# A change to a kernel

A Trainium2 kernel in raw Bass. Each change is traced through the code before it is run; then its result is given, and at the end why.

## The inputs

From the reference program:

~~~python
D_MODEL = 1024
BATCH = 1
SEQ = 256
DEPTH = 1
CHUNK = 64
Q_BLOCK = 128
SB_HEADS = 8
SB_HEAD_DIM = 64
SB_WIDTH = SB_HEADS * SB_HEAD_DIM
RW_HEADS = 8
RW_HEAD_DIM = 64
RW_WIDTH = RW_HEADS * RW_HEAD_DIM
W_LORA = 64
A_LORA = 64
G_LORA = 128
GN_EPS = RW_HEAD_DIM * 1e-5
N_BRANCH = 2
SB_COLS = 3 * SB_WIDTH
RW_COLS = 3 * RW_WIDTH + W_LORA + A_LORA + G_LORA
GATE_COLS = N_BRANCH * D_MODEL
IN_COLS = SB_COLS + RW_COLS + GATE_COLS
D_FF = ((8 * D_MODEL + 3 * 256 - 1) // (3 * 256)) * 256
RMS_EPS = 1e-6
MEM_LEN = 256
ATT_WIDTH = D_MODEL // 2
HEAD_DIM = 64
N_ATT_HEADS = ATT_WIDTH // HEAD_DIM
CONV_WIDTH = D_MODEL - ATT_WIDTH
CONV_K = 3
DILATED_PATTERNS = ((128, 1), (512, 4), (2048, 16))
N_MEM_HEADS = 4
MEM_HEAD_DIM = D_MODEL // N_MEM_HEADS
D_FF_2 = 4 * D_MODEL
NORM_EPS = 1e-6
NEG_INF = -1e30
IN_COLS_2 = 3 * ATT_WIDTH + 3 * CONV_WIDTH
_drawn_inputs = setup_inputs
def setup_inputs(seed=0):
    out = dict(first_inputs(seed))
    for name, value in second_inputs(seed + 1).items():
        if name != "x":
            out[name + "_2"] = value
    return out
def setup_inputs(seed=0):
    import zlib
    import numpy as np
    out = dict(_drawn_inputs(seed))
    spreads = {}
    factors = {'lnx_b': 4.558,
     'g_mix_2': 6.088,
     'g_attn_out_2': 8.0,
     'g_conv_out_2': 8.0,
     'g_xattn_2': 8.0,
     'g_mem_2': 8.0,
     'g_mlp_2': 7.439,
     'g_final_2': 2.725}
    for name, (base, spread) in spreads.items():
        noise = np.random.default_rng([zlib.crc32(name.encode()), seed]).standard_normal(out[name].shape)
        drawn = base * np.exp(spread * noise) if base else spread * noise
        out[name] = __import__('jax').numpy.asarray(drawn.astype(out[name].dtype))
    for name, factor in factors.items():
        out[name] = (out[name] * factor).astype(out[name].dtype)
    return out
~~~

## The kernel

This version passes the check below. Parts that the changes do not touch are left out, as marked.

~~~python
import concourse.bass as bass
from concourse import mybir
from contextlib import ExitStack
import numpy as np
P = 128
SEQ = 256
NT = SEQ // P
D = 1024
KD = D // P
HW = 512
NPAIR = HW // P
HD = 64
# ... lines 13 to 16 left out
DFF = ((8 * D + 3 * 256 - 1) // (3 * 256)) * 256
DFF2 = 4 * D
FF_CHUNKS = DFF // 256
# ... lines 20 to 33 left out
def shape_constants():
# ... lines 35 to 53 left out
    for m in (1, 2, 4, 8, 16, 32):
        two = (ci // (2 * m)) == (cj // (2 * m))
# ... lines 56 to 70 left out
def block_kernel(nc, A, out, dbg=None):
# ... lines 72 to 79 left out
    with ctx:
# ... lines 81 to 83 left out
        def sem(name):
            if name not in sems:
                sems[name] = ctx.enter_context(nc.semaphore(name))
            return sems[name]
# ... lines 88 to 94 left out
        XR = 85
        xres = at("xres", XR, [P, NT, D])
        A0 = 93
        xh = at("xh", A0, [P, KD, SEQ], f32r)
        xl = at("xl", A0 + 8, [P, KD, SEQ], f32r)
# ... lines 100 to 163 left out
        rs_mem, rs = rs2[:, 0], rs2[:, 1]
        dg["att"] = at("dg_att", W + 50, [P, NT, P])
        fa = [at(f"fa{i}", W + 0 + 2 * i, [P, 2 * SEQ]) for i in range(2)]
# ... lines 167 to 172 left out
        att = at("att", W + 12, [P, NT, HW])
        cv = at("cv", W + 16, [P, 3, NPAIR, SEQ])
        m2h = at("m2h", W + 28, [P, KD, SEQ], f32r)
        m2l = at("m2l", W + 36, [P, KD, SEQ], f32r)
# ... lines 177 to 181 left out
        memh = at("memh", W + 71, [P, KD, SEQ], f32r)
        meml = at("meml", W + 79, [P, KD, SEQ], f32r)
        mem = at("mem", W + 87, [P, NT, D])
        vm = at("vm", W + 87, [P, NT, D])
        qm = at("qm", W, [P, KD, SEQ])
        mp = [at(f"mp{i}", W + 8 + 4 * i, [P, NT, SEQ]) for i in range(2)]
        mq = [at(f"mq{i}", W + 10 + 4 * i, [P, NT, SEQ]) for i in range(2)]
        omh = at("omh", W + 16, [P, KD, SEQ], f32r)
        oml = at("oml", W + 24, [P, KD, SEQ], f32r)
# ... lines 191 to 203 left out
        def norm_sem(st, what):
            return sem("norm_" + what)
        def nth(st, what, n):
            return sum(EVENTS[what].get(o, 0) for o in ORDER[:ORDER.index(st)]) + n
        PS = ctx.enter_context(nc.psum_tensor("PS", [P, 8 * 512], f32))
        def bank(b):
            return PS[:, b * 512:(b + 1) * 512]
        def C(name):
            a, b = CCOL[name]
            return cst[:, a:b]
# ... lines 214 to 216 left out
        def par_col(name, i=0):
            c = PCOL[name] + i
            return par[:, c:c + 1]
# ... lines 220 to 234 left out
        def rows_unit(w, k0, k, c0=0, n=D):
# ... lines 236 to 245 left out
        U_O = [rows_unit(A["w_o"][0], 2 * i, 2) for i in range(4)]
        U_KM = [cols_unit(w_kv, 0)]
        U_F = {}
# ... lines 249 to 260 left out
        O2_TILE = (0, 2, 4, 6)
        U_O2 = [rows_unit(A["w_out_2"], k, 2) for k in O2_TILE]
        U_QM = [cols_unit(A["w_q_mem_2"], 256 * c) for c in range(4)]
        U_OM = [rows_unit(A["w_o_mem_2"], 2 * i, 2) for i in range(4)]
        U_M = {}
# ... lines 266 to 274 left out
        FF_BODY, FF_TURNS = 2, (FF_CHUNKS - 3) // 2
        FF2_BODY, FF2_TURNS = 6, (FF2_CHUNKS - 4) // 6
        FF_STEP, FF2_STEP = 3 * FF_BODY, 2 * FF2_BODY
        FF_FIRST, FF2_FIRST = U_F["g", 2], U_M["u", 2]
        VM_BANKS = (0, 1, 4, 5)
# ... lines 280 to 285 stand in the diff
                sp.dma_start(xres[:, t, :], A["x"][0, t * P:(t + 1) * P, :]).then_inc(sem(f"x_loaded{t}"), 16)
            def load(u, n=0, step=0, shift=0):
                s = u % RING
                src, width = units[u]
                src = src(shift * n)
                if u == 0:
                    for q in range(4):
                        sp.dma_start(raw[0][:, q * EARLY[0]:(q + 1) * EARLY[0]].rearrange("p (k n) -> p k n", n=width),
                                     src[:, 2 * q:2 * q + 2]).then_inc(sem(f"quarter{q}_loaded") if q < 3 else raw_loaded[0], 16)
# ... lines 295 to 297 left out
                sp.dma_start(raw[s][:].rearrange("p (k n) -> p k n", n=width), src).then_inc(raw_loaded[s], 16)
            for u in range(FF_FIRST):
# ... lines 300 to 307 left out
                if u == U_O[1]:
                    sp.wait_ge(sem("rwo"), NT)
                    sp.dma_start(mem[:], A["mem_2"][0].rearrange("(t p) n -> p t n", p=P)).then_inc(sem("mem_loaded"), 16)
                    sp.dma_start(xres[:], A["x"][0].rearrange("(t p) n -> p t n", p=P)).then_inc(sem("x_loaded0"), 16)
# ... lines 312 to 330 left out
        def _(pe):
            def mm(o, l, r, start, stop, **kw):
                return nc.tensor.matmul(o, l, r, start=start, stop=stop, **kw)
            def slot(h):
                return 4 * (h % 2) + h // 2
            def split(u, n, later=0):
                if u not in EARLY:
# ... lines 338 to 347 stand in the diff
                            part = k * n // EARLY[u] + 1
                            if between and part > 1:
                                between(part)
                            if part * EARLY[u] < UNIT:
                                pe.wait_ge(sem(f"part_split{u}"), part)
                            else:
                                pe.wait_ge(sem("unit_split"), u + 1)
                        if st:
                            pe.wait_ge(norm_sem(st, "xT"), nth(st, "xT", max(k + 1, 2)))
                        for f in range(n // P):
                            o = PS[:, b * 512 + f * SEQ:b * 512 + (f + 1) * SEQ]
                            fs = slice(f * P, (f + 1) * P)
                            mm(o, wh[:, k, fs], hi[:, k, :], k == 0 and f == 0, False, skip_group_check=True)
                            mm(o, wh[:, k, fs], lo[:, k, :], False, False, skip_group_check=True)
                            last = mm(o, wl[:, k, fs], hi[:, k, :], False, k == kt - 1, skip_group_check=True)
                    last.then_inc(sem("units_used"), 1)
                    return
# ... lines 365 to 372 stand in the diff
                        last = mm(o, wl[:, k, fs], hi[:, k, :], False, k == kt - 1)
# ... lines 374 to 380 stand in the diff
                nc_ = n // 512
                if end:
                    steps = [(k, t, c) for t in range(NT) for c in range(nc_) for k in range(kt)]
                else:
                    steps = [(k, t, c) for k in range(kt) for t in range(NT) for c in range(nc_)]
                for k, t, c in steps:
                    ts = slice(t * P, (t + 1) * P)
                    o = bank(b[t * nc_ + c] if isinstance(b, tuple) else b + t * nc_ + c)
                    ns = slice(c * 512, (c + 1) * 512)
                    mm(o, hi[:, k0 + k, ts], wh[:, k, ns], first and k == 0, False)
                    mm(o, hi[:, k0 + k, ts], wl[:, k, ns], False, False)
# ... lines 392 to 397 stand in the diff
                    pe.wait_ge(norm_sem(st, "dg"), nth(st, "dg", t + 1))
                    for f in range(nf):
                        last = mm(PS[:, b * 512 + f * SEQ + t * P:b * 512 + f * SEQ + (t + 1) * P],
# ... lines 401 to 419 stand in the diff
                for n, s_ in enumerate(sts):
                    for t in range(NT):
                        last = mm(PS[:, b * 512 + n * SEQ + t * P:b * 512 + n * SEQ + (t + 1) * P], one[:], dg[s_][:, t, :], True, True)
                last.then_inc(norm_sem(st, "row"), 1)
# ... lines 424 to 429 left out
            transpose_in("n1", xres, 4, lambda t, c: pe.wait_ge(sem(f"x_loaded{t}"), 16))
# ... lines 431 to 580 left out
            for p_ in range(NPAIR):
# ... lines 582 to 587 left out
                for e in range(2):
                    last = mm(PS[:, (4 + e) * 512 + SEQ:(4 + e) * 512 + 384], sk[half(e), p_, P:SEQ], sq[half(e), p_, P:SEQ], False, True,
                              skip_group_check=True)
# ... lines 591 to 606 left out
            def place(g):
                return g // 2, g % 2, (g // 2) ^ (g % 2)
# ... lines 609 to 616 left out
            def state_values(g):
                tt, c, x = place(g)
                for j in range(NPAIR):
                    for e in range(2):
                        o = (2 + g % 2) * 512 + j * HD
                        mm(PS[half(e), o:o + HD], kt_[half(c), tt, head(2 * j + e)], vt_[half(c), tt, head(2 * j + e)], j == 0, False,
                           skip_group_check=True)
# ... lines 624 to 644 left out
            def y_state(g):
                tt, c, x = place(g)
                pe.wait_ge(sem("y_values"), tt + 1)
                for j in range(NPAIR):
                    for e in range(2):
                        last = mm(y_at(tt, c, e, j), St[half(e), g, j, :], eP[half(e), j, g * CHUNK:(g + 1) * CHUNK], False, False,
                                  skip_group_check=True)
# ... lines 652 to 714 left out
            for i in range(2):
                pe.wait_ge(sem("merge_a"), i + 1)
                by_feature(U_RO[i], rwoh, rwol, 2 * i)
            for i, u in enumerate(U_O):
                pe.wait_ge(sem("merged"), i // 2 + 1)
                by_token(u, mh, ml, 2 * i, 4, i == 0, i == 3)
                if i == 1:
# ... lines 722 to 732 stand in the diff
                    if i == 0:
                        scale_row("n2", 4)
                    by_feature(U_F["u", i], xh, xl, 2 * (i % 2) + 1, None, None, later)
                if i:
                    pe.wait_ge(sem("ff_h"), i + FF_BODY * n)
                    by_token(U_F["d", i - 1], fh[(i - 1) % 2], fl[(i - 1) % 2], 0, 4, i == 1, i == FF_CHUNKS, later)
            ffn(0)
            ffn(1)
            with pe.Fori(0, FF_TURNS) as n:
                for k in range(FF_BODY):
# ... lines 743 to 756 stand in the diff
                pe.wait_ge(sem("d_p"), 2 * h + 2)
                if h < 2:
# ... lines 759 to 763 left out
                    last = nc.tensor.transpose(PS[:, b:b + P], dp[h % 2][:, c * P:(c + 1) * P], C("ident"))
# ... lines 765 to 804 left out
            for i, u in enumerate(U_O2):
                if i < 2:
                    pe.wait_ge(norm_sem("att", "xT"), nth("att", "xT", NPAIR))
                else:
                    pe.wait_ge(sem("conv_xT"), NPAIR)
# ... lines 810 to 822 stand in the diff
                    pe.wait_ge(sem("m_exp"), 2 * (h - 1))
                for t in range(NT):
# ... lines 825 to 835 left out
                        last = nc.tensor.transpose(PS[:, b:b + P], mp[h % 2][:, t, mt * P:(mt + 1) * P], C("ident"))
# ... lines 837 to 845 left out
                last.then_inc(sem("m_o"), 1)
            def memory_out(i):
# ... lines 848 to 854 stand in the diff
            logits(1)
            by_feature(U_QM[3], xh, xl, 1)
# ... lines 857 to 863 left out
            memory_out(0)
            outputs(2)
# ... lines 866 to 880 stand in the diff
            mlp(0)
            mlp(1)
# ... lines 883 to 902 left out
        def _(act):
            chain = [0]
            def A_(o, i, f, **kw):
                return nc.scalar.activation(o, i, f, **kw)
# ... lines 907 to 910 left out
            def hi(u, n=0, step=0):
# ... lines 912 to 914 left out
                if u >= RING:
                    act.wait_ge(sem("units_used"), u - RING + 1 + step * n)
                A_(whi[u % RING][:], raw[u % RING][:], ACT.Copy).then_inc(sem("hi_done"), 1)
            def after(u):
                hi(u + RING)
                act.wait_ge(sem("units_used"), u + 1)
            def deviation(st, src, ready, width=D):
                c = NORM[st]
                for t in range(NT):
                    ready(t)
                    A_(junk[:, 0:width], src(t), ACT.Square, accum_out=col(c + t)).then_inc(norm_sem(st, "sq"), 1)
                    act.wait_ge(norm_sem(st, "sq"), nth(st, "sq", t + 1))
                    A_(col(c + 2 + t), col(c + t), ACT.Sqrt, scale=1.0 / width, bias=col(EPS)).then_inc(norm_sem(st, "sd"), 1)
            def part_ready(base, u, t, c):
                if (t, c) == (NT - 1, 1):
                    act.wait_ge(sem("units_used"), u + 1)
                else:
                    act.wait_ge(sem("part_done"), base + 2 * t + c + 1)
            def deviation_halves(st, src, ready):
                c = NORM[st]
                for t in range(NT):
                    ready(t, 0)
                    A_(junk[:, 0:512], src(t, 0), ACT.Square, accum_out=col(c + t)).then_inc(norm_sem(st, "sq"), 1)
                    act.wait_ge(norm_sem(st, "sq"), nth(st, "sq", 2 * t + 1))
                    link(A_(col(SQ2 + t), col(c + t), ACT.Identity, scale=1.0 / D, bias=col(EPS)))
                    ready(t, 1)
                    A_(junk[:, 512:D], src(t, 1), ACT.Square, accum_out=col(c + 4 + t)).then_inc(norm_sem(st, "sq"), 1)
                    act.wait_ge(norm_sem(st, "sq"), nth(st, "sq", 2 * t + 2))
                    A_(col(c + 2 + t), col(c + 4 + t), ACT.Sqrt, scale=1.0 / D, bias=col(SQ2 + t)).then_inc(norm_sem(st, "sd"), 1)
            def squares(st, src, t):
                if t:
                    act.wait_ge(norm_sem(st, "sq"), nth(st, "sq", t))
                A_(junk[:], src, ACT.Square, accum_out=col(NORM[st] + t)).then_inc(norm_sem(st, "sq"), 1)
            def root(st):
                c = NORM[st]
                act.wait_ge(norm_sem(st, "sq"), nth(st, "sq", NT))
                A_(col(c + 2, NT), col(c, NT), ACT.Sqrt, scale=1.0 / D, bias=col(EPS)).then_inc(norm_sem(st, "sd"), 1)
# ... lines 952 to 961 stand in the diff
            nc.scalar.preload_act_table_set("sqrt_and_others")
            act.wait_ge(sem("eps_set"), 1)
            act.wait_ge(sem("par_loaded"), 16)
            def hi_part(u, q):
                w = EARLY[u]
                whole = (q + 1) * w == UNIT
# ... lines 968 to 974 stand in the diff
            for q in range(2):
                hi_part(1, q)
# ... lines 977 to 1008 left out
            A_(eX[:], sg[:], ACT.Exp, scale=-c0).then_inc(sem("decays"), 1)
# ... lines 1010 to 1013 left out
            act.wait_ge(norm_sem("n1", "dg"), nth("n1", "dg", 1))
            for t in range(NT):
                A_(sv[:, t, :], bank(2 + t), ACT.Copy, scale=col(NORM["n1"] + 4 + t)).then_inc(sem("sv_ready"), 1)
# ... lines 1017 to 1060 left out
            for j in range(2):
                A_(sboh[:, 2 * j:2 * j + 2, :], bank(6 + j).rearrange("p (f t) -> p f t", f=2), ACT.Copy).then_inc(sem("sbo_hi"), 1)
# ... lines 1063 to 1069 left out
            def y_round(tt):
                act.wait_ge(sem("y_done"), tt + 1)
                A_(rwoh[:, :, tt * P:(tt + 1) * P], yc[:, :, tt * P:(tt + 1) * P], ACT.Copy).then_inc(sem("rwo_hi"), 1)
# ... lines 1073 to 1092 left out
            for i, u in enumerate(U_RO):
                act.wait_ge(sem("merge_sum"), i + 1)
                A_(mh[:, 4 * i:4 * i + 4, :], gates[:, 4 * i:4 * i + 4, :], ACT.Copy).then_inc(sem("merged_hi"), 1)
                hi(u + RING)
            act.wait_ge(sem("mem_loaded"), 16)
            for t in range(NT):
                squares("mem", mem[:, t, :], t)
# ... lines 1100 to 1122 stand in the diff
            def ffn(i, n=0):
                later = FF_BODY * n
                hi(U_F["g", i] + RING, n, FF_STEP)
                act.wait_ge(sem("ff_gate"), i + 1 + later)
                A_(fa[i % 2][:], fa[i % 2][:], ACT.Silu).then_inc(sem("ff_silu"), 1)
                if i == FF_CHUNKS - 1:
                    nc.scalar.preload_act_table_set("sqrt_and_others")
                act.wait_ge(sem("ff_out"), i + 1 + later)
                if i >= 2:
                    act.wait_ge(sem("units_used"), U_F["d", i - 2] + 1 + FF_STEP * n)
                A_(fh[i % 2][:].rearrange("p f t -> p (f t)"), fb[i % 2][:], ACT.Copy).then_inc(sem("ff_hi"), 1)
# ... lines 1134 to 1139 left out
                for k in range(FF_BODY):
                    ffn(2 + k, n)
# ... lines 1142 to 1148 stand in the diff
            for u in U_QK2:
                hi(u + RING)
            hi(U_V2[0] + RING)
            after(U_V2[1])
            for t in range(NT):
                A_(v2[:, t, :], bank(2 + t), ACT.Copy, scale=col(NORM["n3"] + 4 + t)).then_inc(sem("v2_ready"), 1)
            for i in range(NH + 1):
# ... lines 1156 to 1165 left out
                if 1 <= i <= NH:
# ... lines 1167 to 1170 left out
                    A_(dq[h % 2][:], PS[:, (2 + h % 2) * 512:(2 + h % 2) * 512 + 384], ACT.Copy).then_inc(sem("d_q"), 1)
            hi(FILL2[NH - 1] + RING)
            nc.scalar.preload_act_table_set("sqrt_and_others")
            deviation("att", lambda t: att[:, t, :], lambda t: act.wait_ge(sem("att_raw"), t + 1), HW)
# ... lines 1175 to 1181 stand in the diff
            def values_evac(t):
                for c in range(2):
                    part_ready(PART_VM, U_VM[3], t, c)
                    A_(vm[:, t, c * 512:(c + 1) * 512], bank(VM_BANKS[2 * t + c]), ACT.Copy, scale=col(NORM["mem"] + 4 + t)) \
                        .then_inc(sem("vm_ready"), 1)
            values_evac(0)
            for j in range(NPAIR):
                act.wait_ge(sem("conv_n"), j + 1)
                A_(m2h[:, 4 + j, :], cv[:, 0, j, :], ACT.Copy).then_inc(sem("conv_hi"), 1)
            values_evac(1)
            hi(U_VM[2] + RING)
            hi(U_VM[3] + RING)
# ... lines 1194 to 1202 stand in the diff
                    act.wait_ge(sem("m_T"), h - 1)
                for t in range(NT):
                    A_(mp[h % 2][:, t, :], PS[:, (2 + h % 2) * 512 + t * SEQ:(2 + h % 2) * 512 + (t + 1) * SEQ], ACT.Exp,
                       bias=col(MMX + 2 * h + t), scale=256 ** -0.5, accum_out=col(MSUM + 2 * h + t)) \
                        .then_inc(sem("m_exp"), 1)
            def weights_evac(h):
# ... lines 1209 to 1211 left out
                A_(mq[h % 2][:].rearrange("p m t -> p (m t)"), bank(4 + h % 2), ACT.Copy).then_inc(sem("m_q"), 1)
# ... lines 1213 to 1230 left out
            hi(U_QM[3] + RING)
            nc.scalar.preload_act_table_set("sqrt_and_others")
            outputs_hi(2)
# ... lines 1234 to 1242 stand in the diff
                if i >= 2:
                    act.wait_ge(sem("units_used"), U_M["d", i - 2] + 1 + FF2_STEP * n)
                A_(fh[i % 2][:].rearrange("p f t -> p (f t)"), fa[i % 2][:], ACT.Square).then_inc(sem("mlp_hi"), 1)
                hi(U_M["u", i] + RING, n, FF2_STEP)
# ... lines 1247 to 1255 left out
            deviation_halves("fin", lambda t, h: xres[:, t, 512 * h:512 * h + 512],
                             lambda t, h: act.wait_ge(norm_sem("fin", "x"), nth("fin", "x", 2 * t + h + 1)))
        @block.vector
        def _(dve):
# ... lines 1260 to 1265 left out
            def lo(u, n=0, step=0):
# ... lines 1267 to 1271 left out
            def diagonal(st):
                c = NORM[st]
                for t in range(NT):
                    dve.wait_ge(norm_sem(st, "sd"), nth(st, "sd", t + 1))
                    link(V.reciprocal(col(c + 4 + t), col(c + 2 + t)))
                    V.tensor_scalar(dg[st][:, t, :], C("ident"), col(c + 4 + t), None, ALU.mult).then_inc(norm_sem(st, "dg"), 1)
            def inverse(st):
                c = NORM[st]
                dve.wait_ge(norm_sem(st, "sd"), nth(st, "sd", 1))
                link(V.reciprocal(col(c + 4, NT), col(c + 2, NT)))
                for t in range(NT):
                    last = V.tensor_scalar(dg[st][:, t, :], C("ident"), col(c + 4 + t), None, ALU.mult)
                last.then_inc(norm_sem(st, "dg"), 1)
            def spread(row):
# ... lines 1286 to 1295 stand in the diff
            V.memset(col(GEPS), HD * 1e-5).then_inc(sem("eps_set"), 1)
            dve.wait_ge(sem("ident_loaded"), 16)
            dve.wait_ge(sem("par_loaded"), 16)
            def lo_part(u, q):
                w = EARLY[u]
                whole = (q + 1) * w == UNIT
                p_ = slice(q * w, (q + 1) * w)
                dve.wait_ge(sem("hi_done" if whole else f"part_hi{u}"), u + 1 if whole else q + 1)
# ... lines 1304 to 1310 stand in the diff
            inverse("n1")
            for i in range(2):
# ... lines 1313 to 1316 left out
            dve.wait_ge(norm_sem("n1", "rs"), nth("n1", "rs", 1))
            for i, u in enumerate(U_RW):
                s = stg[i % 2]
                dve.wait_ge(sem("units_used"), u + 1)
                if i:
                    dve.wait_ge(sem("mixed"), i)
                V.tensor_tensor(s[:, :, 1:SEQ + 1], two(RW_BANK[i]), spread(rs1[:]), ALU.mult).then_inc(sem("out_evac"), 1)
# ... lines 1324 to 1360 left out
            def queries(i):
                dst = (sq, sk)[i // 2]
                dve.wait_ge(sem("units_used"), U_QK[i] + 1)
# ... lines 1364 to 1431 left out
                dve.wait_ge(sem("units_used"), U_G[i] + 1)
# ... lines 1433 to 1455 left out
            def place(g):
                return g // 2, g % 2, (g // 2) ^ (g % 2)
# ... lines 1458 to 1512 left out
            def gate(i, u, base):
                dve.wait_ge(sem("units_used"), u + 1)
# ... lines 1515 to 1523 left out
            for i, u in enumerate(U_RO):
# ... lines 1525 to 1529 left out
                                ALU.subtract).then_inc(sem("merged"), 1)
                lo(u + RING)
# ... lines 1532 to 1538 stand in the diff
                    dve.wait_ge(sem("units_used"), u + 1)
                else:
                    dve.wait_ge(sem("part_done"), base + 2 * t + c + 1)
            def post(st, gain, loaded, b, then):
# ... lines 1543 to 1545 left out
                for t in range(NT):
                    for c in range(2):
                        h = slice(512 * c, 512 * c + 512)
                        dve.wait_ge(norm_sem(st, "sq"), nth(st, "sq", 2 * t + c + 1))
                        V.tensor_tensor(tmp[:, t, h], bank(b + 2 * t + c), gain[:, h], ALU.mult).then_inc(norm_sem(st, "y"), 1)
                    dve.wait_ge(norm_sem(st, "sd"), nth(st, "sd", t + 1))
                    link(V.reciprocal(col(n + 4 + t), col(n + 2 + t)))
                    dve.wait_ge(norm_sem(st, "y"), nth(st, "y", 2 * t + 2))
# ... lines 1554 to 1557 left out
            def residual(base, u, b, then):
                for t in range(NT):
                    for c in range(2):
# ... lines 1561 to 1568 stand in the diff
                lo(u + RING)
                if u == U_O[3]:
                    lo(U_KM[0] + RING)
# ... lines 1572 to 1578 stand in the diff
                dve.wait_ge(sem("km_evac"), j + 1)
                link(V.tensor_tensor(km[:, 2 * j:2 * j + 2, :], km[:, 2 * j:2 * j + 2, :], spread(rs_mem), ALU.mult))
            dve.wait_ge(norm_sem("n2", "rs"), nth("n2", "rs", 1))
            def ffn(i, n=0):
                later = FF_BODY * n
                dve.wait_ge(sem("units_used"), U_F["g", i] + 1 + FF_STEP * n)
                if i >= 2:
                    dve.wait_ge(sem("ff_out"), i - 1 + later)
                V.tensor_tensor(pair(fa[i % 2]), two(2 * (i % 2)), spread(rs), ALU.mult).then_inc(sem("ff_gate"), 1)
                lo(U_F["g", i] + RING, n, FF_STEP)
                dve.wait_ge(sem("units_used"), U_F["u", i] + 1 + FF_STEP * n)
                if i >= 2:
                    dve.wait_ge(sem("ff_hi"), i - 1 + later)
                V.tensor_tensor(pair(fb[i % 2]), two(2 * (i % 2) + 1), spread(rs), ALU.mult).then_inc(sem("ff_up"), 1)
                dve.wait_ge(sem("ff_up"), i + 1 + later)
                dve.wait_ge(sem("ff_silu"), i + 1 + later)
                V.tensor_tensor(fb[i % 2][:], fa[i % 2][:], fb[i % 2][:], ALU.mult).then_inc(sem("ff_out"), 1)
                dve.wait_ge(sem("ff_hi"), i + 1 + later)
# ... lines 1597 to 1605 left out
                for k in range(FF_BODY):
                    ffn(2 + k, n)
# ... lines 1608 to 1614 stand in the diff
                dve.wait_ge(sem("units_used"), u + 1)
                V.tensor_tensor(dst[:, 2 * (i % 2):2 * (i % 2) + 2, :], two(i % 2), spread(rs), ALU.mult).then_inc(sem("out2_evac"), 1)
                lo(u + RING)
# ... lines 1618 to 1620 left out
            for i in range(NH):
# ... lines 1622 to 1635 left out
                dve.wait_ge(sem("units_used"), FILL2[i] + 1)
                dst = cv[:, i // 2, 2 * (i % 2):2 * (i % 2) + 2, :] if i < 6 else km[:, 2 * (i - 4):2 * (i - 4) + 2, :]
                V.tensor_tensor(dst, two(i % 2), spread(rs if i < 6 else rs_mem), ALU.mult).then_inc(sem("out2_evac"), 1)
# ... lines 1639 to 1654 left out
            for t in range(NT):
                V.tensor_tensor(att[:, t, :].rearrange("p (h e) -> p h e", h=NH), bank(6 + t).rearrange("p (h e) -> p h e", h=NH),
                                col(DRL + NH * t, NH).unsqueeze(2).broadcast_to([P, NH, HD]), ALU.mult).then_inc(sem("att_raw"), 1)
            tap(1)
# ... lines 1659 to 1665 stand in the diff
            link(V.reciprocal(crs[:], crs[:]))
            for j in range(NPAIR):
                V.scalar_tensor_tensor(out=cv[:, 0, j, :], in0=cv[:, 0, j, :], scalar=par_col("g_conv_out_2", j), in1=crs[:],
                                       op0=ALU.mult, op1=ALU.mult).then_inc(sem("conv_n"), 1)
            for j in range(NPAIR):
                dve.wait_ge(sem("conv_hi"), j + 1)
                V.tensor_tensor(m2l[:, 4 + j, :], cv[:, 0, j, :], m2h[:, 4 + j, :].bitcast(f32), ALU.subtract) \
                    .then_inc(sem("conv_xT"), 1)
            lo(U_VM[2] + RING)
            lo(U_VM[3] + RING)
# ... lines 1676 to 1685 stand in the diff
                link(V.tensor_reduce(out=col(MMX + 2 * h, 2), in_=bank(2 + h % 2).rearrange("p (t m) -> p t m", t=2), axis=AX.X,
                                     op=ALU.max, negate=True))
# ... lines 1688 to 1694 left out
            def outputs_rest(h):
                dve.wait_ge(sem("om_hi"), h + 1)
                V.tensor_tensor(oml[:, 2 * h:2 * h + 2, :], bank(6 + h % 2).rearrange("p (e t) -> p e t", e=2),
                                omh[:, 2 * h:2 * h + 2, :].bitcast(f32), ALU.subtract).then_inc(sem("om"), 2)
# ... lines 1699 to 1715 left out
            lo(U_QM[3] + RING)
            outputs_rest(2)
            outputs_rest(3)
# ... lines 1719 to 1732 stand in the diff
                    dve.wait_ge(sem("mlp_h"), i - 1 + later)
                V.tensor_tensor(fb[i % 2][:], fa[i % 2][:], fa[i % 2][:], ALU.mult).then_inc(sem("mlp_sq"), 1)
                dve.wait_ge(sem("mlp_sq"), i + 1 + later)
                dve.wait_ge(sem("mlp_hi"), i + 1 + later)
# ... lines 1737 to 1751 left out
            for t in range(NT):
                dve.wait_ge(norm_sem("fin", "sd"), nth("fin", "sd", t + 1))
# ... lines 1754 to 1760 left out
def kernel(**inputs):
# ... lines 1762 to 1771 left out
    for name, a in given.items():
        arrays[f"in_{name}_dram"] = a
        A[name] = nc.dram_tensor(f"in_{name}_dram", a.shape, _mybir.dt.from_np(a.dtype), kind="ExternalInput").ap()
# ... lines 1775 to 1778 left out
~~~

## The check

Each version is built for the chip and then run in the instruction-level simulator with its race detector on. The run must end, and the outputs must be finite and agree with the reference within bounds. A version can fail by a data race, a semaphore race, a deadlock, NaN or inf, wrong values, a read of memory that it has not written, or a refusal by the build. The simulator fills memory that was never written with NaN and refuses most reads of bytes that still belong to an earlier tile. The race detector takes semaphore waits and drains, with what follows from them, as order. Queue order serves between TensorE's matmuls and transposes, except in the row-tile case below; on another engine it does not order a compute instruction's write after an earlier compute instruction's read, whatever the distance. It also counts as data races, when nothing orders them, two engines on one PSUM bank and 32-partition quadrant, reads included; two matmuls from different row tiles of one tiling mode into one bank and quadrant; and two Pool instructions in which different Q7 cores both read or both write the same 16 partitions, the cores being counted from each operand's start partition. A wait on an engine's compute instruction covers its earlier compute instructions. Most reads of SBUF or PSUM bytes last written under another tensor's name are refused, padding included.

## Change 1, to the kernel above

~~~diff
--- before.py
+++ after.py
@@ -280,6 +280,16 @@
         RW_BANK = [(0, 1, 3)[i % 3] for i in range(len(U_RW))]
         EARLY = {0: UNIT // 4, 1: UNIT // 2}
         block = ctx.enter_context(nc.Block())
+        def from_bank(b):
+            return lambda f: (b + f // 2, f % 2)
+        def with_next(f):
+            return f // 2 * 2 + 1
+        def alone_last(f):
+            return (0, 1, 2, 3, 7, 6, 6, 7)[f]
+        def paired(f):
+            return (1, 2, 4, 5)[f // 2], f % 2
+        def alone(f):
+            return ((4, 0), (5, 0), (6, 0), (7, 0), (0, 0), (1, 0), (1, 1), (0, 1))[f]
         @block.sync
         def _(sp):
             for t in range(NT):
@@ -338,10 +348,26 @@
                     pe.wait_ge(sem("unit_split"), u + 1 + later)
                 return (whi[u % RING][:].rearrange("p (k n) -> p k n", n=n),
                         wlo[u % RING][:].rearrange("p (k n) -> p k n", n=n))
-            def by_feature(u, hi, lo, b, st=None, between=None, later=0):
+            def by_feature(u, hi, lo, b, st=None, between=None, later=0, amidst=None):
                 n = units[u][1]
                 kt = UNIT // n
                 wh, wl = split(u, n, later)
+                if st and u not in EARLY:
+                    for k in range(kt):
+                        pe.wait_ge(norm_sem(st, "hi"), nth(st, "hi", k + 1))
+                        for f in range(n // P):
+                            o = PS[:, b * 512 + f * SEQ:b * 512 + (f + 1) * SEQ]
+                            fs = slice(f * P, (f + 1) * P)
+                            mm(o, wh[:, k, fs], hi[:, k, :], k == 0 and f == 0, False, skip_group_check=True)
+                            mm(o, wl[:, k, fs], hi[:, k, :], False, False, skip_group_check=True)
+                        if between and k == 0:
+                            between(k)
+                        pe.wait_ge(norm_sem(st, "xT"), nth(st, "xT", k + 1))
+                        for f in range(n // P):
+                            o = PS[:, b * 512 + f * SEQ:b * 512 + (f + 1) * SEQ]
+                            last = mm(o, wh[:, k, f * P:(f + 1) * P], lo[:, k, :], False, k == kt - 1, skip_group_check=True)
+                    last.then_inc(sem("units_used"), 1)
+                    return
                 if u in EARLY:
                     for k in range(kt):
                         if k * n % EARLY[u] == 0:
@@ -365,8 +391,8 @@
                 for f in range(n // P):
                     o = PS[:, b * 512 + f * SEQ:b * 512 + (f + 1) * SEQ]
                     for k in range(kt):
-                        if st and f == 0:
-                            pe.wait_ge(norm_sem(st, "xT"), nth(st, "xT", max(k + 1, 2)))
+                        if amidst:
+                            amidst(f, k)
                         fs = slice(f * P, (f + 1) * P)
                         mm(o, wh[:, k, fs], hi[:, k, :], k == 0, False)
                         mm(o, wh[:, k, fs], lo[:, k, :], False, False)
@@ -374,7 +400,7 @@
                     if between and f < n // P - 1:
                         between(f)
                 last.then_inc(sem("units_used"), 1)
-            def by_token(u, hi, lo, k0, b, first, end, later=0):
+            def by_token(u, hi, lo, k0, b, first, end, later=0, between=None):
                 n = units[u][1]
                 kt = UNIT // n
                 wh, wl = split(u, n, later)
@@ -392,6 +418,8 @@
                     last = mm(o, lo[:, k0 + k, ts], wh[:, k, ns], False, end and k == kt - 1)
                     if end and k == kt - 1 and (t, c) != (NT - 1, nc_ - 1):
                         last.then_inc(sem("part_done"), 1)
+                        if between:
+                            between(t, c)
                 last.then_inc(sem("units_used"), 1)
             def transpose_scaled(st, src, nf, b):
                 for t in range(NT):
@@ -401,19 +429,46 @@
                                   src[:, t, f * P:(f + 1) * P], dg[st][:, t, :], True, True)
                         if t == NT - 1:
                             last.then_inc(norm_sem(st, "T"), 1)
-            def transpose_in(st, src, b, ready, filler=0):
+            def turn_in(st, src, t, f, place):
+                b, c = place(f)
+                o = b * 512 + c * SEQ + t * P
+                last = nc.tensor.transpose(PS[:, o:o + P], src[:, t, f * P:(f + 1) * P], C("ident"))
+                if t == NT - 1:
+                    last.then_inc(norm_sem(st, "T"), 1)
+            def transpose_in(st, src, b, ready):
                 for t in range(NT):
                     for f in range(KD):
                         if f % 4 == 0:
                             ready(t, f // 4)
-                        if filler and t == 0 and f == 6:
-                            pe.wait_ge(sem("km_evac"), filler)
-                        last = nc.tensor.transpose(PS[:, b * 512 + f * SEQ + t * P:b * 512 + f * SEQ + (t + 1) * P],
-                                                   src[:, t, f * P:(f + 1) * P], C("ident"))
-                        if t == NT - 1:
-                            last.then_inc(norm_sem(st, "T"), 1)
-            def residual_in(st, b, filler=0):
-                transpose_in(st, xres, b, lambda t, c: pe.wait_ge(norm_sem(st, "x"), nth(st, "x", 2 * t + c + 1)), filler)
+                        turn_in(st, src, t, f, lambda f: (b + f // 2, f % 2))
+            def row_ready(st, t, c):
+                pe.wait_ge(norm_sem(st, "x"), nth(st, "x", 2 * t + c + 1))
+            def keys_around(st, u):
+                def amidst(f, k):
+                    if f == 1 and k in (0, 4):
+                        for g in range(KD):
+                            if g % 4 == 0:
+                                row_ready(st, k // 4, g // 4)
+                            turn_in(st, xres, k // 4, g, paired)
+                by_feature(u, memh, meml, 3, amidst=amidst)
+            def early_rows(st):
+                def between(t, c):
+                    if (t, c) == (1, 0):
+                        row_ready(st, 0, 0)
+                        for g in (0, 1, 2, 3):
+                            turn_in(st, xres, 0, g, alone)
+                        row_ready(st, 0, 1)
+                        for g in (4, 5, 6, 7):
+                            turn_in(st, xres, 0, g, alone)
+                return between
+            def late_rows(st):
+                row_ready(st, 1, 0)
+                for g in (0, 1, 2, 3):
+                    turn_in(st, xres, 1, g, alone)
+            def last_rows(st):
+                row_ready(st, 1, 1)
+                for g in (4, 5, 6, 7):
+                    turn_in(st, xres, 1, g, alone)
             def scale_row(st, b):
                 pe.wait_ge(norm_sem(st, "dg"), nth(st, "dg", 1))
                 sts = ("mem", "n2") if st == "n2" else (st,)
@@ -722,11 +777,12 @@
                     pe.wait_ge(sem("merge_sum"), 2)
                     transpose_in("mem", mem, 0, lambda t, c: pe.wait_ge(sem("mem_loaded"), 16))
             pe.wait_ge(norm_sem("mem", "xT"), nth("mem", "xT", KD))
-            by_feature(U_KM[0], memh, meml, 3)
-            residual_in("n2", 0, 1)
+            keys_around("n2", U_KM[0])
             def ffn(i, n=0):
                 later = FF_STEP * n
                 if i < FF_CHUNKS:
+                    if i == 1:
+                        pe.wait_ge(sem("km_evac"), 1)
                     if i >= 2:
                         pe.wait_ge(sem("ff_out"), i - 1 + FF_BODY * n)
                     by_feature(U_F["g", i], xh, xl, 2 * (i % 2), None if i else "n2", None, later)
@@ -743,14 +799,14 @@
                     ffn(2 + k, n)
             for i in range(2 + FF_TURNS * FF_BODY, FF_CHUNKS + 1):
                 ffn(i)
-            by_feature(U_KM[1], memh, meml, 3)
-            residual_in("n3", 0, 2)
+            keys_around("n3", U_KM[1])
             for i, u in enumerate(U_QK2):
                 if i >= 2:
                     pe.wait_ge(sem("out2_evac"), i - 1)
                 by_feature(u, xh, xl, i % 2, None if i else "n3")
                 if i == 0:
                     scale_row("n3", 4)
+            pe.wait_ge(sem("km_evac"), 2)
             for i, u in enumerate(U_V2):
                 by_token(u, xh, xl, 4 * i, 2, i == 0, i == 1)
             def turn(h):
@@ -810,13 +866,14 @@
                 if i == 0:
                     pe.wait_ge(sem("vm_ready"), 2)
                     pe.wait_ge(sem("c_sd"), 1)
-                by_token(u, m2h, m2l, O2_TILE[i], 0, i == 0, i == 3)
-            pe.wait_ge(sem("vm_ready"), 4)
-            residual_in("n4", 4)
+                if i == 3:
+                    pe.wait_ge(sem("vm_ready"), 4)
+                by_token(u, m2h, m2l, O2_TILE[i], 0, i == 0, i == 3, 0, early_rows("n4") if i == 3 else None)
+            late_rows("n4")
             for i in range(2):
-                by_feature(U_QM[i], xh, xl, i, None if i else "n4")
+                by_feature(U_QM[i], xh, xl, i if i else 2, None if i else "n4", None if i else lambda k: last_rows("n4"))
                 if i == 0:
-                    scale_row("n4", 2)
+                    scale_row("n4", 3)
             def logits(h):
                 pe.wait_ge(sem("qm_evac"), h + 1)
                 if h >= 2:
@@ -848,7 +905,7 @@
                 if i == 0:
                     pe.wait_ge(sem("m_exp"), 2 * MEM_HEADS)
                 pe.wait_ge(sem("om"), 2 * (i + 1))
-                by_token(U_OM[i], omh, oml, 2 * i, 0, i == 0, i == 3)
+                by_token(U_OM[i], omh, oml, 2 * i, 0, i == 0, i == 3, 0, early_rows("n5") if i == 3 else None)
             logits(0)
             by_feature(U_QM[2], xh, xl, 0)
             weights_T(0)
@@ -866,15 +923,16 @@
             outputs(3)
             for i in range(1, MEM_HEADS):
                 memory_out(i)
-            residual_in("n5", 4)
+            late_rows("n5")
             def mlp(i, n=0):
                 later = FF2_STEP * n
                 if i < FF2_CHUNKS:
                     if i >= 2:
                         pe.wait_ge(sem("mlp_out"), i - 1 + FF2_BODY * n)
-                    by_feature(U_M["u", i], xh, xl, i % 2, None if i else "n5", None, later)
+                    by_feature(U_M["u", i], xh, xl, i % 2 if i else 2, None if i else "n5",
+                               None if i else lambda k: last_rows("n5"), later)
                     if i == 0:
-                        scale_row("n5", 2)
+                        scale_row("n5", 3)
                 if i:
                     pe.wait_ge(sem("mlp_h"), i + FF2_BODY * n)
                     by_token(U_M["d", i - 1], fh[(i - 1) % 2], fl[(i - 1) % 2], 0, 4, i == 1, i == FF2_CHUNKS, later)
@@ -952,10 +1010,11 @@
             def row_out(st, dst, b, n=SEQ):
                 act.wait_ge(norm_sem(st, "row"), nth(st, "row", 1))
                 A_(dst, PS[:, b * 512:b * 512 + n], ACT.Copy).then_inc(norm_sem(st, "rs"), 1)
-            def round_T(st, g, dst, f0, fs, b):
+            def round_T(st, g, dst, f0, fs, place, last_of):
                 for f in fs:
-                    act.wait_ge(norm_sem(st, "T"), nth(st, "T", f // 2 * 2 + 2))
-                    A_(dst[:, f0 + f, :], PS[:, b * 512 + f * SEQ:b * 512 + (f + 1) * SEQ], ACT.Copy, scale=par_col(g, f)) \
+                    act.wait_ge(norm_sem(st, "T"), nth(st, "T", last_of(f) + 1))
+                    b, c = place(f)
+                    A_(dst[:, f0 + f, :], PS[:, b * 512 + c * SEQ:b * 512 + (c + 1) * SEQ], ACT.Copy, scale=par_col(g, f)) \
                         .then_inc(norm_sem(st, "hi"), 1)
             act.dma_start(cst[:, 0:P], A["consts"][:, 0:P]).then_inc(sem("ident_loaded"), 16)
             act.dma_start(par[:], A["params"]).then_inc(sem("par_loaded"), 16)
@@ -968,7 +1027,7 @@
                 A_(whi[u][:, q * w:(q + 1) * w], raw[u][:, q * w:(q + 1) * w], ACT.Copy) \
                     .then_inc(sem("hi_done" if whole else f"part_hi{u}"), 1)
             for q in range(4):
-                round_T("n1", "norm_mix_pre", xh, 0, range(2 * q, 2 * q + 2), 4)
+                round_T("n1", "norm_mix_pre", xh, 0, range(2 * q, 2 * q + 2), from_bank(4), with_next)
                 act.wait_ge(sem(f"quarter{q}_loaded") if q < 3 else raw_loaded[0], 16)
                 hi_part(0, q)
             act.wait_ge(raw_loaded[1], 16)
@@ -1100,23 +1159,23 @@
             root("mem")
             for u in U_O[:2]:
                 hi(u + RING)
-            round_T("mem", "g_mem_2", memh, 0, range(KD), 0)
+            round_T("mem", "g_mem_2", memh, 0, range(KD), from_bank(0), with_next)
             hi(U_O[2] + RING)
             def post(st, base, u, b):
                 deviation_halves(st, lambda t, c: bank(b + 2 * t + c), lambda t, c: part_ready(base, u, t, c))
-            def pre(st, g, b, filler=0):
+            def pre(st, g, place, last_of, filler=0):
                 act.wait_ge(norm_sem(st, "x"), nth(st, "x", 2))
                 squares(st, xres[:, 0, :], 0)
+                round_T(st, g, xh, 0, range(KD), place, last_of)
+                act.wait_ge(norm_sem(st, "x"), nth(st, "x", 4))
+                squares(st, xres[:, 1, :], 1)
+                root(st)
                 if filler:
                     act.wait_ge(sem("units_used"), U_KM[filler - 1] + 1)
                     A_(km[:, 2 * filler - 2:2 * filler, :], bank(3).rearrange("p (f t) -> p f t", f=2), ACT.Copy) \
                         .then_inc(sem("km_evac"), 1)
-                round_T(st, g, xh, 0, range(KD), b)
-                act.wait_ge(norm_sem(st, "x"), nth(st, "x", 4))
-                squares(st, xres[:, 1, :], 1)
-                root(st)
             post("p1", PART_O, U_O[3], 4)
-            pre("n2", "norm_ffn_pre", 0, 1)
+            pre("n2", "norm_ffn_pre", paired, with_next, 1)
             hi(U_O[3] + RING)
             hi(U_KM[0] + RING)
             row_out("n2", rs2[:].rearrange("p n t -> p (n t)"), 4, 2 * SEQ)
@@ -1142,7 +1201,7 @@
             for i in range(2 + FF_TURNS * FF_BODY, FF_CHUNKS):
                 ffn(i)
             post("p2", PART_F, U_F["d", FF_CHUNKS - 1], 4)
-            pre("n3", "g_mix_2", 0, 2)
+            pre("n3", "g_mix_2", paired, with_next, 2)
             hi(U_F["d", FF_CHUNKS - 1] + RING)
             hi(U_KM[1] + RING)
             row_out("n3", rs, 4)
@@ -1175,7 +1234,7 @@
             hi(U_VM[0] + RING)
             act.wait_ge(sem("c_gated"), 1)
             A_(cv[:, 1], cv[:, 0], ACT.Square).then_inc(sem("c_sq"), 1)
-            round_T("att", "g_attn_out_2", m2h, 0, range(NPAIR), 6)
+            round_T("att", "g_attn_out_2", m2h, 0, range(NPAIR), from_bank(6), with_next)
             hi(U_VM[1] + RING)
             act.wait_ge(sem("c_ss"), 1)
             A_(crs[:], PS[:, 2 * 512:2 * 512 + SEQ], ACT.Sqrt, scale=1.0 / HW, bias=col(EPS)).then_inc(sem("c_sd"), 1)
@@ -1194,9 +1253,9 @@
             nc.scalar.preload_act_table_set("sqrt_and_others")
             for u in U_O2[:3]:
                 hi(u + RING)
-            pre("n4", "g_xattn_2", 4)
+            pre("n4", "g_xattn_2", alone, alone_last)
             hi(U_O2[3] + RING)
-            row_out("n4", rs, 2)
+            row_out("n4", rs, 3)
             def exponents(h):
                 act.wait_ge(sem("m_max"), h + 1)
                 if h >= 2:
@@ -1234,9 +1293,9 @@
             outputs_hi(3)
             for u in U_OM[:3]:
                 hi(u + RING)
-            pre("n5", "g_mlp_2", 4)
+            pre("n5", "g_mlp_2", alone, alone_last)
             hi(U_OM[3] + RING)
-            row_out("n5", rs, 2)
+            row_out("n5", rs, 3)
             def mlp(i, n=0):
                 later = FF2_BODY * n
                 act.wait_ge(sem("mlp_out"), i + 1 + later)
@@ -1286,10 +1345,11 @@
                 return row.unsqueeze(1).broadcast_to([P, 2, SEQ])
             def two(b):
                 return bank(b).rearrange("p (f t) -> p f t", f=2)
-            def rest_T(st, g, hi_, lo_, f0, fs, b):
+            def rest_T(st, g, hi_, lo_, f0, fs, place, last_of):
                 for f in fs:
-                    dve.wait_ge(norm_sem(st, "hi"), nth(st, "hi", f // 2 * 2 + 2))
-                    V.scalar_tensor_tensor(out=lo_[:, f0 + f, :], in0=PS[:, b * 512 + f * SEQ:b * 512 + (f + 1) * SEQ],
+                    dve.wait_ge(norm_sem(st, "hi"), nth(st, "hi", last_of(f) + 1))
+                    b, c = place(f)
+                    V.scalar_tensor_tensor(out=lo_[:, f0 + f, :], in0=PS[:, b * 512 + c * SEQ:b * 512 + (c + 1) * SEQ],
                                            scalar=par_col(g, f), in1=hi_[:, f0 + f, :].bitcast(f32),
                                            op0=ALU.mult, op1=ALU.subtract).then_inc(norm_sem(st, "xT"), 1)
             V.memset(col(EPS), 1e-6)
@@ -1304,7 +1364,7 @@
                 V.tensor_tensor(wlo[u][:, p_], raw[u][:, p_], whi[u][:, p_].bitcast(f32), ALU.subtract) \
                     .then_inc(sem("unit_split" if whole else f"part_split{u}"), 1)
             for q in range(4):
-                rest_T("n1", "norm_mix_pre", xh, xl, 0, range(2 * q, 2 * q + 2), 4)
+                rest_T("n1", "norm_mix_pre", xh, xl, 0, range(2 * q, 2 * q + 2), from_bank(4), with_next)
                 lo_part(0, q)
             for q in range(2):
                 lo_part(1, q)
@@ -1532,7 +1592,7 @@
             inverse("mem")
             for u in U_O[:2]:
                 lo(u + RING)
-            rest_T("mem", "g_mem_2", memh, meml, 0, range(KD), 0)
+            rest_T("mem", "g_mem_2", memh, meml, 0, range(KD), from_bank(0), with_next)
             lo(U_O[2] + RING)
             def part_ready(base, u, t, c):
                 if (t, c) == (NT - 1, 1):
@@ -1561,8 +1621,8 @@
                         h = slice(512 * c, 512 * c + 512)
                         part_ready(base, u, t, c)
                         V.tensor_tensor(xres[:, t, h], xres[:, t, h], bank(b + 2 * t + c), ALU.add).then_inc(norm_sem(then, "x"), 1)
-            def pre(st, g, b, u):
-                rest_T(st, g, xh, xl, 0, range(KD), b)
+            def pre(st, g, place, last_of, u):
+                rest_T(st, g, xh, xl, 0, range(KD), place, last_of)
                 inverse(st)
                 if u not in (U_F["d", FF_CHUNKS - 1], U_O[3]):
                     lo(u - 1 + RING)
@@ -1572,7 +1632,7 @@
                 if u == U_F["d", FF_CHUNKS - 1]:
                     lo(U_KM[1] + RING)
             post("p1", gmix, "gmix_loaded", 4, "n2")
-            pre("n2", "norm_ffn_pre", 0, U_O[3])
+            pre("n2", "norm_ffn_pre", paired, with_next, U_O[3])
             def pair(tile):
                 return tile[:].rearrange("p (f t) -> p f t", f=2)
             def key_scale(j):
@@ -1608,7 +1668,7 @@
             for i in range(2 + FF_TURNS * FF_BODY, FF_CHUNKS):
                 ffn(i)
             post("p2", gffn, "gffn_loaded", 4, "n3")
-            pre("n3", "g_mix_2", 0, U_F["d", FF_CHUNKS - 1])
+            pre("n3", "g_mix_2", paired, with_next, U_F["d", FF_CHUNKS - 1])
             dve.wait_ge(norm_sem("n3", "rs"), nth("n3", "rs", 1))
             for i, u in enumerate(U_QK2):
                 dst = (q2, k2)[i // 2]
@@ -1659,7 +1719,7 @@
             diagonal("att")
             tap(0)
             V.tensor_tensor(cv[:, 0], cv[:, 0], cv[:, 2], ALU.mult).then_inc(sem("c_gated"), 1)
-            rest_T("att", "g_attn_out_2", m2h, m2l, 0, range(NPAIR), 6)
+            rest_T("att", "g_attn_out_2", m2h, m2l, 0, range(NPAIR), from_bank(6), with_next)
             for u in U_VM[:2]:
                 lo(u + RING)
             dve.wait_ge(sem("c_sd"), 1)
@@ -1676,10 +1736,10 @@
             for u in U_O2[:2]:
                 lo(u + RING)
             residual(PART_O2, U_O2[3], 0, "n4")
-            pre("n4", "g_xattn_2", 4, U_O2[3])
+            pre("n4", "g_xattn_2", alone, alone_last, U_O2[3])
             def mem_queries(i):
                 dve.wait_ge(sem("units_used"), U_QM[i] + 1)
-                V.tensor_tensor(qm[:, 2 * i:2 * i + 2, :], two(i % 2), spread(rs), ALU.mult).then_inc(sem("qm_evac"), 1)
+                V.tensor_tensor(qm[:, 2 * i:2 * i + 2, :], two(i % 2 if i else 2), spread(rs), ALU.mult).then_inc(sem("qm_evac"), 1)
             dve.wait_ge(norm_sem("n4", "rs"), nth("n4", "rs", 1))
             def head_max(h):
                 dve.wait_ge(sem("m_z"), h + 1)
@@ -1719,14 +1779,14 @@
             for u in U_OM[:2]:
                 lo(u + RING)
             residual(PART_OM, U_OM[3], 0, "n5")
-            pre("n5", "g_mlp_2", 4, U_OM[3])
+            pre("n5", "g_mlp_2", alone, alone_last, U_OM[3])
             dve.wait_ge(norm_sem("n5", "rs"), nth("n5", "rs", 1))
             def mlp(i, n=0):
                 later = FF2_BODY * n
                 dve.wait_ge(sem("units_used"), U_M["u", i] + 1 + FF2_STEP * n)
                 if i >= 2:
                     dve.wait_ge(sem("mlp_sq"), i - 1 + later)
-                V.scalar_tensor_tensor(out=pair(fa[i % 2]), in0=two(i % 2), scalar=0.0, in1=spread(rs), op0=ALU.max, op1=ALU.mult) \
+                V.scalar_tensor_tensor(out=pair(fa[i % 2]), in0=two(i % 2 if i else 2), scalar=0.0, in1=spread(rs), op0=ALU.max, op1=ALU.mult) \
                     .then_inc(sem("mlp_out"), 1)
                 dve.wait_ge(sem("mlp_out"), i + 1 + later)
                 if i >= 2:
~~~

### Trace

1. The diff, in order.
 - Place maps: `paired` uses banks 1, 2, 4, 5, two features each. `alone` uses banks 4, 5, 6, 7 for f 0-3, then 0, 1, 1, 0 for f 4-7.
 - `by_feature`: a new path for `st` outside `EARLY` that waits "hi" then "xT" per k, and a new hook `amidst`. The old xT wait goes.
 - `by_token`: a hook `between` after each part but the last.
 - `transpose_in` loses its filler; new `turn_in`, `keys_around`, `early_rows`, `late_rows`, `last_rows`.
 - n2/n3: transposes move inside the U_KM product (bank 3); km_evac waits move to `ffn` i == 1 and before U_V2.
 - n4/n5: row 0 turns inside unit 3 of U_O2/U_OM; row 1 turns around U_QM[0] or U_M["u", 0], whose output moves to bank 2; `scale_row` moves from bank 2 to 3.
 - ACT: `round_T` takes a place map and `last_of`; in `pre` the km evacuation moves after `root`.
 - DVE: `rest_T` likewise; first `two()` reads move to bank 2.

2. n2, `keys_around`. U_KM[0] is 256 wide with kt = 8, accumulating in bank 3. At f = 1, k = 0, row 0 is transposed; at k = 4, row 1. Can these writes hit banks still being read? Banks 4 and 5 held row 0 of the U_O output. In `post`, DVE waits on `sq` before each multiply, so ACT's Square of that part has finished, and it waits `y` at 2t+2 before the lines leading to xres. Thus x >= 2 (awaited at g = 4, before bank 4 is written) implies banks 4 and 5 are read out. Banks 1, 2 and 3 held the mem transposes, and PE has waited `xT` of mem to KD. Banks 6 and 7, perhaps still holding row 1, are untouched. No conflict here.

3. Consumers in n2. T rises only on t = 1, so T = 2 means bank 1 is complete; ACT f = 0 waits `with_next(0) + 1` = 2. DVE f = 0 waits hi >= 2, after ACT has left bank 1. Middle trip f = 4: T >= 6, bank 4. Last, f = 7: T >= 8, bank 5. PE's transposes write only later banks meanwhile, and its matmuls bank 3 or bank 0. Closed.

4. PE then runs U_F["g", 0] in bank 0, free since mem. Its k loop waits hi k+1, then xT k+1, up to 8. After it, banks 1, 2, 4, 5 are all read, so `scale_row` in bank 4 and U_F["u", 0] in bank 1 are ordered. Bank 2 serves g at i = 1. Bank 3 serves u at i = 1, and `pe.wait_ge(sem("km_evac"), 1)` stands before both.

5. Does the moved evacuation make a cycle? ACT `pre` needs x 2, T 1..8, x 4, then its own sq, and only then units_used of U_KM. PE needs x 1..4 to finish U_KM. DVE's x comes from `post`, which needs from ACT only its `post`, already past. DVE `inverse` waits sd, issued before the km wait. No cycle. For n3, last-ffn output banks 0 and 1 were consumed before ff_h 11, which PE waited on; U_V2 uses banks 2 and 3 after km_evac 2 and after xT.

6. n4, `early_rows`. U_O2[3] runs parts (0,0), (0,1), (1,0), (1,1) in banks 0-3. The hook acts after (1,0). Row 0, f 0-3 go to banks 4-7 after x >= 1. Banks 4 and 5 held vm values; `vm_ready` 4 now stands before unit 3. Banks 6 and 7 held the att transposes, covered by the xT wait at i < 2. f 4-7 go to banks 0 and 1 after x >= 2, so DVE has added both from them. DVE may be reading bank 2 then, which PE does not write. Part (1,1) follows in bank 3.

7. Can PE wait for x inside unit 3 while DVE is held by that unit? Before `residual`, DVE runs `lo(u + RING)` for U_O2[:2], and ACT runs `hi` for U_O2[:3]. The hi lines wait units_used of at most U_O2[2] + 1, already counted when unit 3 runs. Parts 0 and 1 raise part_done before the hook. No deadlock.

8. `late_rows` waits x 3, so bank 2 is free, and turns row 1, f 0-3, giving T = 4. U_QM[0] starts in bank 2: split, hi >= 1, four matmuls, then `last_rows` waits x 4, turns f 4-7 into banks 0 and 1, T = 8. ACT f = 0 needs T >= 1 only, so hi 1 does arrive. The split needs U_QM[0]'s weights before DVE `rest_T` ends; if they came from the `lo(u - 1 + RING)` inside `pre`, this would hang. RING is in left-out lines. The printed addresses help: XR is 85 KiB, and a unit takes 2048 floats, 8 KiB in each of raw, whi and wlo, 24 KiB a slot. Three slots take 72 KiB, which leaves room for constants and is consistent with U_QM[0] being U_O2[1] + 3, whose lo precedes `residual`. The exact value stays unseen; nothing printed points to a smaller ring.

9. ACT and DVE under `alone_last` = (0,1,2,3,7,6,6,7). ACT f 0-3 wait T 1..4, one bank each. f = 4 waits T >= 8, so PE is finished with banks 0 and 1. DVE f = 1 waits hi >= 2 and reads bank 5 while ACT is at 6 or later. DVE f = 4 (bank 0, shared with f = 7) waits hi 8; later features follow with ACT finished. The Trainium skill makes any two engines on one bank and quadrant a collision, reads included; these counts prevent it.

10. Accumulation flags. In the new path only k == 0 and f == 0 has start, with both halves in one bank. The Trainium skill's PSUM page says first_mm clears bits of the whole 2 KiB bank and later flagless matmuls overwrite where clear. So f = 1 overwrites first, then adds. Transposes inside the group go to other banks: bank 3 against 1, 2, 4, 5, and bank 2 against 0, 1. The open sums survive.

11. Later banks in n4. `scale_row` in bank 3 follows x 4 and xT 8. `mem_queries(0)` reads bank 2, matching PE; i = 1, 2, 3 use 1, 0, 1 on both sides. logits(0) writes bank 2 after qm_evac 1, and logits(1) writes bank 3 after qm_evac, which follows the `rs` copied out of it.

12. n5: `om` 8 before U_OM[3] covers banks 6 and 7; the weights banks 4 and 5 were evacuated before the outputs used them, though that PE wait is left out. U_M["u", 0] is in bank 2 on PE and DVE; loop bodies use i >= 2, so parity banks 0 and 1, read out by xT 8. The down product's banks 4-7 are likewise free.

13. SBUF. xh and xl are rewritten after T, which covers all earlier PE reads (FILL2, U_QM[3]); memh is a separate region, so rounding n2 during U_KM is safe. Transposes read xres halves 0-511 and 512-1023 after the matching x. Positional arguments match the new signatures. No new name is read unwritten.

14. Weighing: the riskiest access is the row-0 transpose into banks 0 and 1 while the residual is still draining; `row_ready(st, 0, 1)` closes it. The remaining doubt is the unseen RING and left-out callers with `st`. The forecast is a pass.

Verdict before the run: it passes the check (chance of passing: 83 in 100).

### Result

The version passed the check. It also gave the right result on a Trainium2 chip.

## Why change 1 passed

A near version failed with a data race:

~~~text
PsumBankConflict: PSUM bank conflict (core 0): PE WRITE(PS) and the earlier DVE READ(PS) both use PSUM bank 3, partitions 0-31, and nothing orders them: the earlier instruction is DVE instruction #444 and engine PE is only synchronized with DVE instructions through #443.
Prior Instruction I-7740 : DVE TensorTensor wait:S[units_used]>=86 out=[dt.float32@xres_62_set+1536:[[2048, 128], [1, 512]]] in=[dt.float32@xres_62_set+1536:[[2048, 128], [1, 512]], dt.float32@PS_set+1536:[[4096, 128], [1, 512]]] op=AluOpType.add  update:S[norm_x]++1
[cut]
~~~

From that version to this one (the hunks that bear on the fault; 5 others are left out):

~~~diff
--- before.py
+++ after.py
@@ -873,7 +872,7 @@
             late_rows("n4")
             for i in range(2):
-                by_feature(U_QM[i], xh, xl, i if i else 3, None if i else "n4", None if i else lambda k: last_rows("n4"))
+                by_feature(U_QM[i], xh, xl, i if i else 2, None if i else "n4", None if i else lambda k: last_rows("n4"))
                 if i == 0:
-                    scale_row("n4", 2)
+                    scale_row("n4", 3)
             def logits(h):
                 pe.wait_ge(sem("qm_evac"), h + 1)
@@ -931,8 +930,8 @@
                     if i >= 2:
                         pe.wait_ge(sem("mlp_out"), i - 1 + FF2_BODY * n)
-                    by_feature(U_M["u", i], xh, xl, i % 2 if i else 3, None if i else "n5",
+                    by_feature(U_M["u", i], xh, xl, i % 2 if i else 2, None if i else "n5",
                                None if i else lambda k: last_rows("n5"), later)
                     if i == 0:
-                        scale_row("n5", 2)
+                        scale_row("n5", 3)
                 if i:
                     pe.wait_ge(sem("mlp_h"), i + FF2_BODY * n)
@@ -1741,5 +1740,5 @@
             def mem_queries(i):
                 dve.wait_ge(sem("units_used"), U_QM[i] + 1)
-                V.tensor_tensor(qm[:, 2 * i:2 * i + 2, :], two(i % 2 if i else 3), spread(rs), ALU.mult).then_inc(sem("qm_evac"), 1)
+                V.tensor_tensor(qm[:, 2 * i:2 * i + 2, :], two(i % 2 if i else 2), spread(rs), ALU.mult).then_inc(sem("qm_evac"), 1)
             dve.wait_ge(norm_sem("n4", "rs"), nth("n4", "rs", 1))
             def head_max(h):
@@ -1788,5 +1787,5 @@
                 if i >= 2:
                     dve.wait_ge(sem("mlp_sq"), i - 1 + later)
-                V.scalar_tensor_tensor(out=pair(fa[i % 2]), in0=two(i % 2 if i else 3), scalar=0.0, in1=spread(rs), op0=ALU.max, op1=ALU.mult) \
+                V.scalar_tensor_tensor(out=pair(fa[i % 2]), in0=two(i % 2 if i else 2), scalar=0.0, in1=spread(rs), op0=ALU.max, op1=ALU.mult) \
                     .then_inc(sem("mlp_out"), 1)
                 dve.wait_ge(sem("mlp_out"), i + 1 + later)
~~~

The easiest place to break is the first product of n4 and n5, which now starts before the residual has left all its banks. `late_rows` waits only for `x` 3, so DVE may still be adding part (1,1) out of bank 3. Part (1,0), in bank 2, is already read out. The product is safe because `i if i else 2` (for U_M, `i % 2 if i else 2`) puts it in bank 2, and DVE reads the same bank through `two(i % 2 if i else 2)`. Bank 3 is first rewritten by `scale_row(..., 3)`, which follows `last_rows` and its wait for `x` 4.

The near version had `i if i else 3` and `i % 2 if i else 3`. Its message names a PE write and DVE #444, an add from bank 3 into `xres` at offset 1536, which is t = 1, c = 1. PE was ordered only through #443, likely the add of part (1,0). The PE instruction is not printed; it is likely the first matmul of U_QM[0], since the printed wait on `units_used` for 86 fits `U_O2[3] + 1` when the units are counted in order, while `U_OM[3]` comes eight units later.

The deciding rule, two engines on one bank and quadrant with no order, comes from the message; the PSUM skill page states the same hazard. The printed result also reports a correct run on the chip.

The trace in hindsight. Step 8 decided it: "late_rows waits x 3, so bank 2 is free" is exactly the line on which the near version, using bank 3, fails. Step 11 adds that bank 3 waits for `x` 4. Step 14 named the banks 0 and 1 transposes as riskiest; those are closed by `row_ready(st, 0, 1)`, while the near run shows the tighter margin at bank 3. Step 8's RING of three was inferred from addresses, and step 12 used a left-out wait for banks 4 and 5; the pass leaves no hang or race from either.

To carry over. When a product is started before a residual has drained, match each bank it writes to the exact part count PE has awaited: a wait for the third of four parts frees the third bank, not the fourth.
